# A change to a kernel

A Trainium2 kernel in Tile for eight cores. Each change is traced through the code before it is run; then its result is given, and at the end why.

## The inputs

From the reference program:

~~~python
D_MODEL = 1024
BATCH = 1
SEQ = 1024
DEPTH = 1
HEAD_DIM = 64
QBLK = 128
RMS_EPS = 1e-6
NEG = -1e30
FORCE = 1e30
A_HEADS = 4
A_QK = HEAD_DIM // 2
A_V = HEAD_DIM
B_HEADS = 4
B_KV = 2
B_WINDOW = 128
C_HEADS = 8
C_KV = 2
CMP_LEN = 32
CMP_STRIDE = 16
CMP_HID = 128
SLC_LEN = 64
SLC_TOPN = 8
SLC_QBLK = 64
C_WINDOW = 512
A_W = A_HEADS * A_V
B_W = B_HEADS * HEAD_DIM
C_W = C_HEADS * HEAD_DIM
D_MIX = A_W + B_W + C_W
KV_B = B_KV * HEAD_DIM
KV_C = C_KV * HEAD_DIM
N_GATES = 3 * C_HEADS
SPLIT_SIZES = (A_W, A_W, A_W, A_W, B_W, KV_B, KV_B, B_W, C_W, KV_C, KV_C, KV_C, KV_C, KV_C, KV_C, N_GATES, C_W)
IN_COLS = 4 * A_W + 2 * B_W + 2 * KV_B + 2 * C_W + 6 * KV_C + N_GATES
kernel_name = 'hybrid_diffattn_swa_nsa_parallel_heads'
_drawn_inputs = setup_float32
def setup_float32(seed: int = 0) -> dict:
    key = jax.random.key(0)
    ks = jax.random.split(key, 17)
    f32 = jnp.float32
    nrm = lambda k, shape, sc: jax.random.normal(k, shape, dtype=f32) * sc
    return {
        'x': nrm(ks[0], (BATCH, SEQ, D_MODEL), 1.0),
        'norm_w': 1.0 + nrm(ks[1], (DEPTH, D_MODEL), 0.02),
        'w_in': nrm(ks[2], (DEPTH, D_MODEL, IN_COLS), D_MODEL ** -0.5),
        'w_out': nrm(ks[3], (DEPTH, D_MIX, D_MODEL), D_MIX ** -0.5),
        'diff_lq1': nrm(ks[4], (DEPTH, A_QK), 0.1),
        'diff_lk1': nrm(ks[5], (DEPTH, A_QK), 0.1),
        'diff_lq2': nrm(ks[6], (DEPTH, A_QK), 0.1),
        'diff_lk2': nrm(ks[7], (DEPTH, A_QK), 0.1),
        'diff_subln': 1.0 + nrm(ks[8], (DEPTH, A_V), 0.02),
        'sinks': nrm(ks[9], (DEPTH, B_HEADS), 1.0),
        'cmp_pe_k': nrm(ks[10], (DEPTH, CMP_LEN, HEAD_DIM), 0.1),
        'cmp_pe_v': nrm(ks[11], (DEPTH, CMP_LEN, HEAD_DIM), 0.1),
        'cmp_wk1': nrm(ks[12], (DEPTH, CMP_LEN * HEAD_DIM, CMP_HID), (CMP_LEN * HEAD_DIM) ** -0.5),
        'cmp_wk2': nrm(ks[13], (DEPTH, CMP_HID, HEAD_DIM), CMP_HID ** -0.5),
        'cmp_wv1': nrm(ks[14], (DEPTH, CMP_LEN * HEAD_DIM, CMP_HID), (CMP_LEN * HEAD_DIM) ** -0.5),
        'cmp_wv2': nrm(ks[15], (DEPTH, CMP_HID, HEAD_DIM), CMP_HID ** -0.5),
        'final_norm': 1.0 + nrm(ks[16], (D_MODEL,), 0.02),
    }
def setup_float32(seed=0):
    import zlib
    import numpy as np
    out = dict(_drawn_inputs(seed))
    spreads = {}
    factors = {'norm_w': 4.959,
     'diff_lq1': 4.69,
     'diff_lk1': 5.856,
     'diff_lq2': 8.0,
     'diff_lk2': 8.0,
     'diff_subln': 8.0,
     'sinks': 8.0,
     'cmp_pe_k': 8.0,
     'cmp_pe_v': 4.816,
     'cmp_wk1': 3.094,
     'cmp_wk2': 3.08,
     'final_norm': 2.86}
    for name, (base, spread) in spreads.items():
        noise = np.random.default_rng([zlib.crc32(name.encode()), seed]).standard_normal(out[name].shape)
        drawn = base * np.exp(spread * noise) if base else spread * noise
        out[name] = jnp.asarray(drawn.astype(out[name].dtype))
    for name, factor in factors.items():
        out[name] = (out[name] * factor).astype(out[name].dtype)
    return out
def setup_inputs():
    return {k: jnp.asarray(v).astype(jnp.bfloat16) for k, v in setup_float32(0).items()}
~~~

## The kernel

This version passes the check below. Parts that the changes do not touch are left out, as marked.

~~~python
import numpy as np
from concourse import mybir
import concourse.bass as bass
AF = mybir.ActivationFunctionType
ALU = mybir.AluOpType
AX = mybir.AxisListType
bf16 = mybir.dt.bfloat16
f16 = mybir.dt.float16
f32 = mybir.dt.float32
ALL = [list(range(8))]
BIG = 60000.0
def input_shard_spec():
# ... lines 13 to 15 left out
def _const_masks():
# ... lines 17 to 19 left out
    tri1 = BIG * (f > p)
    tri2 = BIG * (p > f)
    edge1 = BIG * (f <= p)
    edge2 = BIG * (p <= f)
    stair = BIG * ((f - 56) > np.floor((p - 31) / 16.0))
    return np.concatenate([ident, -BIG * ident, tri1, edge1, tri2, edge2, stair], 1).astype(np.float16)
def _const_cmaskT():
    n = np.arange(128)[:, None]
    t = np.arange(1024)[None, :]
    return (BIG * ((16 * n + 31 > t) & (n < 64))).astype(np.float16)
def _const_k():
    t = np.arange(1024)
    out = np.zeros((8, 4, 33, 1024), np.float32)
    for c in range(8):
# ... lines 34 to 36 left out
        out[c, 2, t // 64, t] = -BIG
        tb = np.arange(640) + 512 * (c % 2) - 128
        out[c, 3, 16, :640] = np.where(tb >= 0, _slope(4, c // 2) * tb, -BIG)
# ... lines 40 to 66 left out
VB, GL = 128, 193
F3 = 196
def kernel(tc, ins, outs):
# ... lines 70 to 78 left out
    tm4 = nc.tensor.snap((tpid % 2) * 4)
# ... lines 80 to 84 left out
    with tc.sbuf_pool(name="sb", bufs=1) as sp, tc.sbuf_pool(name="pp", bufs=20) as ppool, \
# ... lines 86 to 93 left out
        dma(out=xk[:], in_=x[0, bass.ds(pid * 128, 128), :])
# ... lines 95 to 102 left out
            dma(out=t[:, :, 0:hi - lo], in_=wv_[:, :, lo:hi])
            return t
        kall = sp.tile([128, 4, 1024], f16, name="kall")
        qall = sp.tile([128, 4, 1024], f16, name="qall")
        kA, kW, kS, kB = (kall[:, i, :] for i in range(4))
        qA, qW, qS, qB = (qall[:, i, :] for i in range(4))
        kC = sp.tile([128, 128], f16, name="kC")
        wqa = wload(0, 256)
        wka = wload(256, 512)
        wva = wload(512, 768)
        ckv = ck_d[bass.ds(pid, 1)].rearrange("o r i t -> (o r) i t")
        wqc0 = wload(1792, 2048)
        dma(out=kall[64:97, :, :], in_=ckv)
        wqc1 = wload(2048, 2304)
# ... lines 117 to 131 left out
        dma(out=kC[64:97, :], in_=ckc_d[bass.ds(pid, 1), :, :].rearrange("o r t -> (o r) t"))
        held["d"].append(dma(out=wc1[:, 1], in_=ins["cmp_wv1"][0].rearrange("(l p) h -> p l h", p=128)))
        xo = sp.tile([128, 1024], bf16, name="xo")
        cfs = sp.tile([128, 68], f32, name="cfs")
        cforce, sinkp = cfs[:, 0:64], cfs[:, 64:68]
        dma(out=cfs[:], in_=cfs_d[bass.ds(pid, 1), :, :].rearrange("o p b -> (o p) b"))
        sinkb = sp.tile([128, 1], bf16, name="sinkb")
        dma(out=sinkb[:], in_=ins["sinks"][0:1, bass.ds(half, 1)].partition_broadcast(128))
# ... lines 140 to 142 left out
        def xload(b):
            dma(out=xo[16 * b:16 * b + 16, :], in_=x[0, bass.ds(pid * 16 + 128 * b, 16), :])
# ... lines 145 to 149 left out
        lq = sp.tile([128, 4, 32], bf16, name="lq")
# ... lines 151 to 153 left out
        for k in range(0, 8, 4):
            for i, (lo, n, off) in enumerate(((0, 256, 768), (256, 256, 1536), (512, 512, 3096))):
                gload(k, lo, n, off)
                if k == 0 and i < 2:
                    for m in range(2):
                        dma(out=lq[:, 2 * i + m, :], in_=ins[lqn[2 * i + m]][0, :].partition_broadcast(128))
# ... lines 160 to 172 left out
        with tc.manual_schedule(engines={ET.PE, ET.DVE, ET.Activation, ET.Pool}):
            eps = sp.tile([128, 1], f32, name="eps")
            nc.vector.memset(eps[:], 1e-6)
            warm = sp.tile([128, 1], f32, name="warm")
# ... lines 177 to 182 stand in the diff
            snd2 = sp.tile([128, 8, F2], f16, name="snd2")
            nc.gpsimd.memset(snd2[64:128, :, 256:384], 0.0)
            nc.gpsimd.memset(snd2[:, :, VS:F2].rearrange("p s (a d) -> p s a d", d=65)[:, :, :, 64:65], 1.0)
            snd3 = sp.tile([128, 8, F3], f16, name="snd3")
            nc.gpsimd.memset(snd3[:, :, VB + 64:VB + 65], 1.0)
            land1 = sp.tile([128, 8, F1], f16, name="land1")
# ... lines 189 to 199 stand in the diff
            nc.gpsimd.memset(VC[:], 0.0)
            nc.gpsimd.memset(VC[0:64, 64:65], 1.0)
            identb = sp.tile([32, 32], bf16, name="identb")
            nc.vector.tensor_copy(identb[:], ident[0:32, 0:32])
# ... lines 204 to 209 left out
            def norm_steps(xin, i, dst):
                st = {}
                def a():
                    junk = sp.tile([128, 1024], bf16, name="junk")
                    nc.scalar.activation(junk[:], xin, AF.Square, scale=1.0 / 32, accum_out=ss[:, i:i + 1])
                def b():
                    if i == 0:
                        nc.scalar.activation(rs[:, i:i + 1], ss[:, i:i + 1], AF.Sqrt, bias=eps[:, 0:1])
                        nc.vector.reciprocal(rs[:, i:i + 1], rs[:, i:i + 1])
                        nc.scalar.activation(warm[:], ss[:, i:i + 1], AF.Exp)
                    else:
                        nc.gpsimd.tensor_scalar(out=rs[:, i:i + 1], in0=ss[:, i:i + 1], scalar1=1e-6, scalar2=None, op0=ALU.add)
                        nc.gpsimd.tensor_tensor(out=rs[:, i:i + 1], in0=rs[:, i:i + 1], in1=mhalf[:, 0:1], op=ALU.pow)
                def c():
                    st["xn"] = sp.tile([128, 1024], f16, name="xn")
                    nc.vector.tensor_scalar(out=st["xn"][:], in0=xin, scalar1=rs[:, i:i + 1], scalar2=None, op0=ALU.mult)
                def d(g):
                    T = p1.tile([128, 4, 128], f16, name="s1")
                    for k in range(4):
                        nc.tensor.transpose(T[:, k, :], st["xn"][:, (4 * g + k) * 128:(4 * g + k + 1) * 128], ident)
                    if g == 0:
                        nc.vector.tensor_tensor(out=dst[:, 0:4, :], in0=T[:],
                                                in1=nwf[:, 0:4].unsqueeze(2).broadcast_to([128, 4, 128]), op=ALU.mult)
                    else:
                        for k in range(4):
                            nc.scalar.mul(dst[:, 4 + k, :], T[:, k, :], nwf[:, 4 + k:5 + k])
                return [a, b, c, lambda: d(0), lambda: d(1)]
            xkT = sp.tile([128, 8, 128], f16, name="xkT")
            for f in norm_steps(xk[:], 0, xkT):
# ... lines 239 to 243 left out
                for k in range(8):
                    nc.tensor.matmul(ps, lhsT=xkT[:, k, :], rhs=wt[:, k, lo:hi], start=(k == 0), stop=(k == 7))
            def share(snd, dst, stream):
                with tc.collective(replica_groups=ALL, shared_outs=[dst], sems=1, stream=stream) as cc:
# ... lines 248 to 255 stand in the diff
                    return len(self.kb[j]) == self.wb + 1 and self.kb[j][0] == k
                def p1(self):
                    self.nm2 = sm.tile([128, 2, 4], f32, name="nm2")
                    self.two = []
                    pieces = []
                    for j in range(self.n):
                        ks = self.kb[j]
                        if len(ks) > 4:
                            self.two.append(j)
                            pieces.append((j, 1, ks[:len(ks) - 4]))
                            ks = ks[len(ks) - 4:]
                        pieces.append((j, 0, ks))
# ... lines 268 to 276 left out
                    def step(es):
                        S = p1.tile([128, 512], f32, name="s1")
                        o = 0
                        runs = []
# ... lines 281 to 288 stand in the diff
                                nc.tensor.matmul(S[:, o + (w_ - 1) * 128:o + w_ * 128], lhsT=negI, rhs=tri1, start=False, stop=True,
                                                 skip_group_check=True)
                            r = runs[-1] if runs else None
                            if r and r[2] == part and r[3] == w_ and r[1] + r[4] == j:
                                r[4] += 1
                            else:
                                runs.append([o, j, part, w_, 1])
                            o += w_ * 128
                        for o, j, part, w_, m in runs:
                            nc.vector.tensor_reduce(out=self.nm2[:, part, j:j + m],
                                                    in_=S[:, o:o + m * w_ * 128].rearrange("p (a c) -> p a c", a=m),
                                                    axis=AX.X, op=ALU.max, negate=True)
                    return [lambda es=es: step(es) for es in banks]
                def m1(self):
                    nm = self.nm2[:, 0, 0:self.n]
                    if self.two:
                        a, b = self.two[0], self.two[-1] + 1
                        nc.vector.tensor_tensor(out=self.nm2[:, 0, a:b], in0=self.nm2[:, 0, a:b], in1=self.nm2[:, 1, a:b], op=ALU.min)
# ... lines 307 to 313 stand in the diff
                    blocks = {}
                    for j in range(self.n):
                        for k in self.kb[j]:
# ... lines 317 to 326 left out
                    def step(es):
                        S = p2.tile([128, 512], f32, name="s2")
                        p = ppool.tile([128, 512], bf16, name="P")
                        o = 0
# ... lines 331 to 337 stand in the diff
                                    nc.tensor.matmul(S[:, o + i * 128:o + i * 128 + 128], lhsT=negI, rhs=tri2, start=False, stop=True,
                                                     skip_group_check=True)
                                if self.edge(j, k):
                                    nc.tensor.matmul(S[:, o + i * 128:o + i * 128 + 128], lhsT=negI, rhs=edge2, start=False, stop=True,
# ... lines 342 to 344 left out
                        nc.scalar.activation(p[:, 0:o], S[:, 0:o], AF.Exp)
                    return [lambda es=es: step(es) for es in banks]
                def pv(self):
                    def step(j):
                        if j == 0:
                            self.acc = pacc.tile([128, 4, 65], f32, name="acc")
                        for k in self.kb[j]:
                            nc.tensor.matmul(self.acc[:, j, :], lhsT=self.P[j, k], rhs=self.V(k),
                                             start=(k == self.kb[j][0]), stop=(k == self.kb[j][-1]))
                    return [lambda j=j: step(j) for j in range(self.n)] + [lambda: self.out(self)]
            def mrow(nm16, q, qbs):
                R = p2.tile([128, 512], f32, name="s2")
                n = len(qbs)
                for j in range(n):
                    nc.tensor.matmul(R[96:97, j * 128:(j + 1) * 128], lhsT=nm16[:, j:j + 1], rhs=ident, start=True, stop=True)
                nc.scalar.copy(q[96:97, qbs[0] * 128:(qbs[0] + n) * 128], R[96:97, 0:n * 128])
            def spread(lst, lo, hi):
                n = len(lst)
                return [(lo + (hi - lo) * (i + 0.5) / n, f) for i, f in enumerate(lst)]
            def run(*groups):
                for _, f in sorted([e for g in groups for e in g], key=lambda e: e[0]):
                    f()
            def stage(cur=None, nxt=None, prev=None, *extra):
                groups = list(extra)
                if cur:
                    groups.append(spread(cur.p2(), 0.0, 0.97))
                if nxt:
                    groups.append(spread(nxt.p1(), 0.0, 0.72))
                    groups.append([(0.74, nxt.m1), (0.86, nxt.m2)])
                if prev:
                    groups.append(spread(prev.pv(), 0.1, 1.0))
                run(*groups)
            gates = land3[:, 1:9, GL:GL + 3]
            oc = sp.tile([128, 8, 64], f32, name="oc")
            och = sp.tile([128, 8, 64], f16, name="och")
            def out_A(u):
                g = slice(u.qbs[0], u.qbs[0] + 4)
                rl = sm.tile([128, 4], f32, name="rl")
                nc.vector.reciprocal(rl[:], u.acc[:, :, 64])
                nc.vector.tensor_tensor(out=oab[:, g, 0:64], in0=u.acc[:, :, 0:64],
                                        in1=rl[:].unsqueeze(2).broadcast_to([128, 4, 64]), op=ALU.mult)
            nsink = sp.tile([128, 4], f32, name="nsink")
# ... lines 387 to 397 stand in the diff
                nc.vector.tensor_tensor(out=oab[:, bass.ds(vm4, 4), 64:128], in0=u.acc[:, :, 0:64],
                                        in1=rl[:].unsqueeze(2).broadcast_to([128, 4, 64]), op=ALU.mult)
            def c_out(acc, qbs, gi, mode, guard=False):
                n = len(qbs)
# ... lines 402 to 408 left out
                nc.vector.tensor_tensor(out=r, in0=r, in1=gates[:, qbs[0]:qbs[0] + n, gi], op=ALU.mult)
                if n == 4:
                    c = slice(qbs[0], qbs[0] + 4)
                    tmp = oc[:, c, :] if mode == "first" else sm.tile([128, 4, 64], f32, name="ct")[:]
                    nc.vector.tensor_tensor(out=tmp, in0=acc[:, :, 0:64], in1=r.unsqueeze(2).broadcast_to([128, 4, 64]), op=ALU.mult)
                    if mode != "first":
                        nc.gpsimd.tensor_tensor(out=(och if mode == "last" else oc)[:, c, :], in0=oc[:, c, :], in1=tmp, op=ALU.add)
                    return
                for j, b in enumerate(qbs):
                    nc.vector.scalar_tensor_tensor(out=(och if mode == "last" else oc)[:, b, :], in0=acc[:, j, 0:64],
                                                   scalar=rl[:, j:j + 1], in1=oc[:, b, :], op0=ALU.mult, op1=ALU.add)
            def vland(t, off):
                return lambda k: t[:, k, off:off + 65]
            def keys(qbs, wb):
                return [list(range(max(0, b - wb), b + 1)) for b in qbs]
            def unit_A(qbs):
                return Unit(kA, qA, qbs, keys(qbs, 8), 8, vland(land1, VA), out_A)
            def unit_W(qbs, mode):
                return Unit(kW, qW, qbs, keys(qbs, 4), 4, vland(land2, VW), lambda u: c_out(u.acc, qbs, 2, mode))
# ... lines 428 to 434 stand in the diff
                def a():
                    mrow(mc[g], qW, qbs)
# ... lines 437 to 443 stand in the diff
                def d():
                    st["acc"] = pacc.tile([128, 4, 65], f32, name="acc")
                    for j in range(4):
                        nc.tensor.matmul(st["acc"][:, j, :], lhsT=st["p"][:, j * 128:(j + 1) * 128], rhs=VC[:], start=True, stop=True)
                def e():
                    c_out(st["acc"], qbs, 0, mode, guard=True)
                return [a, b, d, e]
            XK = sp.tile([128, 1056], f16, name="XK")
            XV = sp.tile([128, 1056], f16, name="XV")
# ... lines 453 to 456 left out
            def compress_steps(i, t):
                def a():
                    nc.vector.tensor_copy(t[0:64, 16:1040].rearrange("p (r t) -> p r t", r=8), land2[64 * i:64 * i + 64, :, 0:128])
                    nc.vector.tensor_copy(t[64:128, 16:1039], t[0:64, 17:1040])
                def b():
                    peT = p2.tile([128, 16], bf16, name="s2")
                    nc.tensor.transpose(peT[:], pe[:, i, :], identb[0:16, 0:16])
                    nc.scalar.copy(t[:, 0:16:2], peT[:, 0:8])
                    nc.scalar.copy(t[:, 1040:1056:2], peT[:, 8:16])
                def c():
                    ps = p2.tile([128, 65], f32, name="s2")
                    for l in range(16):
                        o = slice(0, 64) if l < 8 else slice(1, 65)
                        base = 2 * l if l < 8 else 16 + 2 * l
                        nc.tensor.matmul(ps[:, o], lhsT=wc1[:, i, l, :], rhs=t[:, base:base + 1009:16],
                                         start=(l == 0), stop=True, skip_group_check=True)
                    nc.vector.tensor_copy(hb[:, i:i + 1], ps[:, 0:1])
                    nc.vector.tensor_tensor(out=hb[:, i:i + 1], in0=hb[:, i:i + 1], in1=ps[:, 64:65], op=ALU.add)
                    nc.vector.tensor_scalar(out=z[:, i, 0:63], in0=ps[:, 1:64], scalar1=hb[:, i:i + 1], scalar2=None, op0=ALU.add)
                    nc.scalar.activation(u_[:, i, 0:63], z[:, i, 0:63], AF.Tanh, scale=0.5)
                def d():
                    nc.vector.scalar_tensor_tensor(out=h1[:, i, 0:63], in0=u_[:, i, 0:63], scalar=1.0, in1=z[:, i, 0:63],
                                                   op0=ALU.add, op1=ALU.mult)
                def e():
                    if i == 0:
                        kcp = p2.tile([64, 63], f32, name="s2")
                        nc.tensor.matmul(kcp[:], lhsT=wc2[:, 0:64], rhs=h1[:, 0, 0:63], start=True, stop=True)
                        nc.vector.tensor_scalar(out=kC[0:64, 0:63], in0=kcp[:], scalar1=0.5, scalar2=None, op0=ALU.mult)
                    else:
                        vcp = p2.tile([64, 64], f32, name="s2")
                        nc.tensor.matmul(vcp[0:63, :], lhsT=h1[:, 1, 0:63], rhs=wc2[:, 64:128], start=True, stop=True)
                        nc.vector.tensor_scalar(out=VC[0:63, 0:64], in0=vcp[0:63, :], scalar1=0.5, scalar2=None, op0=ALU.mult)
# ... lines 489 to 497 left out
            def imp_steps():
                st = {}
                def scores(g):
                    SC = p1.tile([128, 4, 64], f32, name="s1")
                    for j in range(4):
                        b = 4 * g + j
                        nc.tensor.matmul(SC[:, j, :], lhsT=qW[0:96, b * 128:(b + 1) * 128], rhs=kC[0:96, 0:64], start=True, stop=False)
                        nc.tensor.matmul(SC[:, j, :], lhsT=negI, rhs=stair[:, 56 - 8 * b:120 - 8 * b], start=False, stop=True)
                    nc.vector.tensor_reduce(out=nmc[:, 4 * g:4 * g + 4], in_=SC[:], axis=AX.X, op=ALU.max, negate=True)
                    if g:
                        nc.vector.tensor_tensor(out=E[:], in0=SC[:], in1=nmc[:, 4:8].unsqueeze(2).broadcast_to([128, 4, 64]), op=ALU.add)
                        nc.scalar.activation(E[:], E[:], AF.Exp)
                    nc.vector.tensor_scalar(out=mc[g][:], in0=nmc[:, 4 * g:4 * g + 4], scalar1=1.0 / 64, scalar2=BIG, op0=ALU.mult, op1=ALU.min)
                def c():
                    nc.vector.tensor_reduce(out=lc[:], in_=E[:], axis=AX.X, op=ALU.add)
                    nc.vector.reciprocal(lc[:], lc[:])
                    nc.vector.tensor_tensor(out=E[:], in0=E[:], in1=lc[:].unsqueeze(2).broadcast_to([128, 4, 64]), op=ALU.mult)
                    Ev = E[:].rearrange("p b n -> p (b n)")
                    nc.vector.scalar_tensor_tensor(out=Ef[:].rearrange("p a i -> p (a i)"), in0=Ev, scalar=1.17549435e-38, in1=Ev,
                                                   op0=ALU.is_ge, op1=ALU.mult)
                def d():
                    impf = imp[:].rearrange("p b j -> p (b j)")
                    nc.vector.tensor_scalar(out=t3[:].rearrange("p b j -> p (b j)"), in0=Ef[:, :, 3], scalar1=0.5, scalar2=None, op0=ALU.mult)
                    nc.vector.tensor_tensor(out=impf, in0=Ef[:, :, 0], in1=Ef[:, :, 1], op=ALU.add)
                    nc.vector.tensor_tensor(out=impf, in0=impf, in1=Ef[:, :, 2], op=ALU.add)
                    nc.vector.tensor_tensor(out=imp[:], in0=imp[:], in1=t3[:], op=ALU.add)
                    release("o", nc.vector.tensor_tensor(out=imp[:, :, 1:16], in0=imp[:, :, 1:16], in1=t3[:, :, 0:15], op=ALU.add))
                    with tc.collective(replica_groups=ALL, shared_outs=[impr[:]], sems=1, stream="d") as cc:
                        (recv,) = cc.sems
# ... lines 527 to 532 stand in the diff
                a0 = impr[:, bass.ds(vg4, 1), :].rearrange("p o f -> p (o f)")
                a1 = impr[:, bass.ds(vg4 + 1, 1), :].rearrange("p o f -> p (o f)")
                a2 = impr[:, bass.ds(vg4 + 2, 1), :].rearrange("p o f -> p (o f)")
                a3 = impr[:, bass.ds(vg4 + 3, 1), :].rearrange("p o f -> p (o f)")
                nc.vector.tensor_tensor(out=scf, in0=a0, in1=a1, op=ALU.add)
                nc.vector.tensor_tensor(out=scf, in0=scf, in1=a2, op=ALU.add)
                nc.vector.tensor_tensor(out=scf, in0=scf, in1=a3, op=ALU.add)
                nc.vector.tensor_tensor(out=scf, in0=scf, in1=cforce, op=ALU.add)
                m8 = sp.tile([128, 4, 8], f32, name="m8")
                rp = sp.tile([128, 4, 16], f32, name="rp")
                for j in range(4):
                    nc.vector.max(m8[:, j, :], sc[:, j, :])
# ... lines 545 to 550 stand in the diff
                nc.vector.tensor_copy(qS[64:80, 512:1024], U[64:80, :])
            def ab_exchange():
                with tc.collective(replica_groups=ALL, shared_outs=[rab[:]], sems=1, stream="e") as cc:
                    (recv,) = cc.sems
                    cc.remote_dma_broadcast_einops(rab[:], oab[:], remote_sem=recv, rearrange="R (S p) b f -> S (b p) R f")
                    cc.wait_inc(recv, 16, acquire=[rab[:]])
            rab = sp.tile([128, 8, 128], f16, name="rab")
            def kcopies():
                nc.vector.tensor_copy(qW[0:64, :].rearrange("p (r t) -> p r t", r=8), land2[0:64, :, 256:384])
# ... lines 560 to 562 left out
            def bcopies():
                nc.vector.tensor_copy(kB[0:64, 0:640].rearrange("p (r t) -> p r t", r=5), land3[64:128, bass.ds(vm4, 5), 0:128])
                nc.vector.tensor_copy(qB[0:64, 0:512].rearrange("p (r t) -> p r t", r=4), land3[0:64, bass.ds(vm4 + 1, 4), 0:128])
# ... lines 566 to 568 left out
            A0, A1 = unit_A([0, 1, 2, 3]), unit_A([4, 5, 6, 7])
            W0, W1 = unit_W([0, 1, 2, 3], "first"), unit_W([4, 5, 6, 7], "mid")
            S0 = unit_S([0, 1, 2, 3], "last")
            S1a, S1b = unit_S([4, 5], "last"), unit_S([6, 7], "last")
# ... lines 573 to 578 left out
            for s in range(4):
                nc.vector.tensor_scalar(out=snd1[0:32, s::4, 0:128], in0=psq[32 * s:32 * s + 32, :, :], scalar1=32.0 ** -0.5,
                                        scalar2=None, op0=ALU.mult)
# ... lines 582 to 587 left out
            for b in range(2):
# ... lines 589 to 591 left out
                for a in range(2):
                    o, i_ = snd2[0:64, 4 * b + a:4 * b + 4:2, 256:384], ps[64 * a:64 * a + 64]
                    if b:
                        nc.vector.tensor_scalar(out=o, in0=i_, scalar1=0.125, scalar2=None, op0=ALU.mult)
# ... lines 596 to 608 left out
            for f in A0.p1():
# ... lines 610 to 628 left out
            for hh in range(2):
                for r in range(2):
                    nc.vector.tensor_scalar(out=s3[0:64, :, hh, r, 0:128], in0=ps[64 * hh:64 * hh + 64, 0:2, :], scalar1=0.125,
                                            scalar2=None, op0=ALU.mult)
# ... lines 633 to 638 left out
            for g in range(2):
                nc.vector.tensor_copy(snd3[:, 4 * g:4 * g + 4, VB:VB + 64],
                                      ps[:, 64 * g:64 * g + 64].unsqueeze(1).broadcast_to([128, 4, 64]))
            eg = sp.tile([128, 24], f32, name="eg")
            nc.scalar.activation(eg[:], ps[:, 128:152], AF.Exp, scale=-1.0)
            nc.vector.tensor_scalar(out=eg[:], in0=eg[:], scalar1=1.0, scalar2=None, op0=ALU.add)
            nc.vector.reciprocal(eg[:], eg[:])
            release("d", nc.vector.tensor_copy(snd3[:, :, GL:GL + 3], eg[:].rearrange("p (s i) -> p s i", s=8)))
            share(snd3[:], land3[:, 1:9, :], "c")
            xoT = sp.tile([128, 8, 128], f16, name="xoT")
            G = sp.tile([128, 1024], f16, name="G")
            gu = sp.tile([128, 1024], f32, name="gu")
            nlam = sp.tile([128, 1], f32, name="nlam")
            y = sp.tile([128, 1024], f16, name="y")
            yT = sp.tile([128, 8, 128], f16, name="yT")
# ... lines 654 to 668 stand in the diff
                    GP = pj.tile([128, 512], f32, name="pj")
                    def mm(ks):
                        for k in ks:
                            nc.tensor.matmul(GP[:], lhsT=xoT[:, k, :], rhs=gw[:, k, c], start=(k == 0), stop=(k == 7))
                    def act():
                        nc.scalar.activation(gu[:, c], GP[:], AF.Tanh, scale=0.5)
                        nc.vector.scalar_tensor_tensor(out=gu[:, c], in0=gu[:, c], scalar=1.0, in1=GP[:], op0=ALU.add, op1=ALU.mult)
                    return [lambda i=i: mm(range(2 * i, 2 * i + 2)) for i in range(4)] + [act]
                def fin():
                    nc.gpsimd.tensor_scalar(out=G[:, 256:1024], in0=gu[:, 256:1024], scalar1=0.5, scalar2=None, op0=ALU.mult)
                    sub4 = sp.tile([128, 64], f32, name="sub4")
                    nc.gpsimd.tensor_scalar(out=sub4[:], in0=sub[:], scalar1=0.4, scalar2=None, op0=ALU.mult)
                    nc.gpsimd.tensor_tensor(out=G[:, 0:256].rearrange("p (h d) -> p h d", h=4), in0=gu[:, 0:256].rearrange("p (h d) -> p h d", h=4),
                                            in1=sub4[:].unsqueeze(1).broadcast_to([128, 4, 64]), op=ALU.mult)
                return half(0) + half(1) + [fin]
            def a_combine():
                nc.vector.scalar_tensor_tensor(out=oa[:], in0=ra[:, :, 1, 0:64], scalar=nlam[:, 0:1], in1=ra[:, :, 0, 0:64],
                                               op0=ALU.mult, op1=ALU.add)
                sq = sp.tile([128, 4, 64], f32, name="sq")
                nc.gpsimd.tensor_tensor(out=sq[:], in0=oa[:], in1=oa[:], op=ALU.mult)
                sa = sp.tile([128, 4], f32, name="sa")
                nc.vector.tensor_reduce(out=sa[:], in_=sq[:], axis=AX.X, op=ALU.add)
                nc.gpsimd.tensor_scalar(out=sa[:], in0=sa[:], scalar1=1.0 / 64, scalar2=1e-6, op0=ALU.mult, op1=ALU.add)
                nc.gpsimd.tensor_tensor(out=sa[:], in0=sa[:], in1=mhalf[:], op=ALU.pow)
                nc.gpsimd.tensor_tensor(out=oa[:], in0=oa[:], in1=sa[:].unsqueeze(2).broadcast_to([128, 4, 64]), op=ALU.mult)
                nc.gpsimd.tensor_tensor(out=y[:, 0:256].rearrange("p (h d) -> p h d", h=4), in0=oa[:],
                                        in1=G[:, 0:256].rearrange("p (h d) -> p h d", h=4), op=ALU.mult)
                for h in range(2):
                    pr = slice(64 * h, 64 * h + 64)
                    nc.gpsimd.tensor_tensor(out=y[pr, 256:512].rearrange("p (h d) -> p h d", h=4), in0=ra[pr, :, h, 64:128],
                                            in1=G[pr, 256:512].rearrange("p (h d) -> p h d", h=4), op=ALU.mult)
            def a_project():
                T = p1.tile([128, 8, 128], f16, name="s1")
                for k in range(4):
                    nc.tensor.transpose(T[:, k, :], y[:, k * 128:(k + 1) * 128], ident)
                nc.vector.tensor_copy(yT[:, 0:4, :], T[:, 0:4, :])
                identB = sp.tile([128, 128], bf16, name="identB")
                nc.gpsimd.tensor_copy(identB[:], ident)
                for n in range(2):
                    c = slice(n * 512, (n + 1) * 512)
                    o = pj.tile([128, 512], f32, name="pj")
                    nc.tensor.matmul(o[:], lhsT=identB[:], rhs=xo[:, c], start=True, stop=True)
                    for k in range(4):
                        nc.tensor.matmul(o[:], lhsT=yT[:, k, :], rhs=wo[:, k, c], start=False, stop=True, skip_group_check=True)
                    O.append(o)
# ... lines 714 to 720 left out
            def c_exchange(lo, n):
                pr = slice(16 * lo, 16 * (lo + n))
                with tc.collective(replica_groups=ALL, shared_outs=[rc[pr]], sems=1, stream=f"c{lo}") as cc:
                    (recv,) = cc.sems
                    cc.remote_dma_broadcast_einops(rc[pr], och[:, lo:lo + n, :], remote_sem=recv, rearrange="R (S p) b f -> S (b p) R f")
                    cc.wait_inc(recv, 16, acquire=[rc[pr]])
            def finish_steps(lo, n):
                m = 16 * n
                pr = slice(16 * lo, 16 * lo + m)
                def a():
                    nc.vector.tensor_tensor(out=y[pr, 512:1024], in0=rc[pr].rearrange("p r f -> p (r f)"), in1=G[pr, 512:1024], op=ALU.mult)
                    T = p1.tile([128, 8, 128], f16, name="s1")
                    for k in range(4):
                        nc.tensor.transpose(T[:, k, 0:m], y[pr, 512 + k * 128:512 + (k + 1) * 128], ident[pr, pr])
                    nc.vector.tensor_copy(yT[:, 4:8, pr], T[:, 0:4, 0:m])
                def b(i):
                    c = slice(i * 512, (i + 1) * 512)
                    for k in range(4, 8):
                        nc.tensor.matmul(O[i][pr, :], lhsT=yT[:, k, pr], rhs=wo[:, k, c], start=False, stop=True, skip_group_check=True)
                    nc.scalar.activation(fj[pr, c], O[i][pr, :], AF.Square, scale=1.0 / 32, accum_out=fs[pr, i:i + 1])
                    nc.vector.tensor_tensor(out=fo[pr, c], in0=O[i][pr, :], in1=fn[pr, c], op=ALU.mult)
                def d():
                    nc.vector.scalar_tensor_tensor(out=fs[pr, 2:3], in0=fs[pr, 0:1], scalar=1e-6, in1=fs[pr, 1:2], op0=ALU.add, op1=ALU.add)
                    nc.gpsimd.tensor_tensor(out=fs[pr, 3:4], in0=fs[pr, 2:3], in1=mhalf[pr, 0:1], op=ALU.pow)
                def e():
                    nc.vector.tensor_scalar(out=yo[pr, 0:512], in0=fo[pr, 0:512], scalar1=fs[pr, 3:4], scalar2=None, op0=ALU.mult)
# ... lines 747 to 751 left out
                    with tc.collective(replica_groups=ALL, shared_outs=[ev[pr]], sems=1, stream=f"e{lo}") as cc:
                        (recv,) = cc.sems
                        cc.remote_dma_broadcast_einops(ev[pr], yo[pr], remote_sem=recv, repeat="R p f -> S p R f")
# ... lines 755 to 758 left out
            def pipe(cur, mid, nxt, prev, *extra):
                groups = [[(lo + (hi - lo) * (i + 0.5) / len(st), f) for i, f in enumerate(st)] for st, lo, hi in extra]
                if cur:
                    groups.append(spread(cur.p2(), 0.0, 1.0))
                if mid:
                    groups.append([(0.0, mid.m1), (0.3, mid.m2)])
                if nxt:
                    groups.append(spread(nxt.p1(), 0.0, 1.0))
                if prev:
                    groups.append(spread(prev.pv(), 0.1, 1.0))
                run(*groups)
# ... lines 770 to 793 stand in the diff
~~~

## The check

Each version is built for the chip and then run in the instruction-level simulator with its race detector on. The run must end, and the outputs must be finite and agree with the reference within bounds. A version can fail by a data race, a semaphore race, a deadlock, NaN or inf, wrong values, a read of memory that it has not written, or a refusal by the build. The simulator fills memory that was never written with NaN and refuses most reads of bytes that still belong to an earlier tile. Tile gives a tile its slot at its first write; tiles of one tag take their slots in the order in which the code first writes them, while other ready work may be reordered; a deadlock over slots is found when the kernel is built. The race detector takes semaphore waits and drains, with what follows from them, as order. Queue order serves between TensorE's matmuls and transposes, except in the row-tile case below; on another engine it does not order a compute instruction's write after an earlier compute instruction's read, whatever the distance. It also counts as data races, when nothing orders them, two engines on one PSUM bank and 32-partition quadrant, reads included; two matmuls from different row tiles of one tiling mode into one bank and quadrant; and two Pool instructions in which different Q7 cores both read or both write the same 16 partitions, the cores being counted from each operand's start partition. A wait on an engine's compute instruction covers its earlier compute instructions. Most reads of SBUF or PSUM bytes last written under another tensor's name are refused, padding included.

## Change 1, to the kernel above

~~~diff
--- before.py
+++ after.py
@@ -177,6 +177,7 @@
             nc.scalar.activation(warm[:], eps[:], AF.Sqrt)
             mhalf = sp.tile([128, 4], f32, name="mhalf")
             nc.gpsimd.memset(mhalf[:], -0.5)
+            nc.gpsimd.memset(kall[96:128, :, :], 0.0)
             snd1 = sp.tile([128, 8, F1], f16, name="snd1")
             nc.gpsimd.memset(snd1[64:128, :, 0:128], 0.0)
             nc.gpsimd.memset(snd1[:, :, VA + 64:F1], 1.0)
@@ -189,11 +190,12 @@
             land2 = sp.tile([128, 8, F2], f16, name="land2")
             land3 = sp.tile([128, 9, F3], f16, name="land3")
             nc.gpsimd.memset(land3[:, 0, :], 0.0)
-            nc.vector.memset(qall[64:96, :, :], 1.0)
+            nc.vector.memset(qall[64:128, :, :], 1.0)
             nc.vector.memset(qS[64:80, 0:512], 0.0)
             nc.gpsimd.memset(kA[32:64, :], 0.0)
             nc.gpsimd.memset(qA[32:64, :], 0.0)
             nc.gpsimd.memset(kC[0:64, :], 0.0)
+            nc.gpsimd.memset(kC[96:128, :], 0.0)
             oab = sp.tile([128, 8, 128], f16, name="oab")
             nc.gpsimd.memset(oab[:, :, 64:128], 0.0)
             VC = sp.tile([128, 65], f16, name="VC")
@@ -248,8 +250,8 @@
                     cc.remote_dma_broadcast_einops(dst, snd, remote_sem=cc.sems[0], rearrange="R p S f -> S p R f")
                     cc.wait_inc(cc.sems[0], 16, acquire=[dst])
             class Unit:
-                def __init__(self, kt, qt, qbs, kb, wb, V, out, fix=None):
-                    self.kt, self.qt, self.qbs, self.kb, self.wb, self.V, self.out, self.fix = kt, qt, qbs, kb, wb, V, out, fix
+                def __init__(self, kt, qt, qbs, kb, wb, V, out, fix=None, post=None):
+                    self.kt, self.qt, self.qbs, self.kb, self.wb, self.V, self.out, self.fix, self.post = kt, qt, qbs, kb, wb, V, out, fix, post
                     self.n = len(qbs)
                     self.P = {}
                 def edge(self, j, k):
@@ -281,8 +283,8 @@
                         for j, part, ks in es:
                             w_ = len(ks)
                             q = self.qbs[j]
-                            nc.tensor.matmul(S[:, o:o + w_ * 128], lhsT=self.qt[0:96, q * 128:(q + 1) * 128],
-                                             rhs=self.kt[0:96, ks[0] * 128:(ks[-1] + 1) * 128], start=True, stop=True)
+                            nc.tensor.matmul(S[:, o:o + w_ * 128], lhsT=self.qt[:, q * 128:(q + 1) * 128],
+                                             rhs=self.kt[:, ks[0] * 128:(ks[-1] + 1) * 128], start=True, stop=True)
                             if self.edge(j, ks[0]):
                                 nc.tensor.matmul(S[:, o:o + 128], lhsT=negI, rhs=edge1, start=False, stop=True, skip_group_check=True)
                             if ks[-1] == self.kb[j][-1]:
@@ -307,7 +309,9 @@
                     self.m16 = sm.tile([128, 4], f16, name="m16")
                     if self.fix:
                         self.fix(self, nm)
-                    nc.vector.tensor_scalar(out=self.m16[:, 0:self.n], in0=nm, scalar1=1.0 / 64, scalar2=BIG, op0=ALU.mult, op1=ALU.min)
+                    nc.vector.tensor_scalar(out=self.m16[:, 0:self.n], in0=nm, scalar1=64.0, scalar2=1.0 / 64, op0=ALU.add, op1=ALU.mult)
+                    if self.post:
+                        self.post(self)
                 def m2(self):
                     mrow(self.m16, self.qt, self.qbs)
                 def p2(self):
@@ -331,7 +335,7 @@
                         for k, js in es:
                             n = len(js) * 128
                             q0 = self.qbs[js[0]] * 128
-                            nc.tensor.matmul(S[:, o:o + n], lhsT=self.kt[0:97, k * 128:(k + 1) * 128], rhs=self.qt[0:97, q0:q0 + n],
+                            nc.tensor.matmul(S[:, o:o + n], lhsT=self.kt[:, k * 128:(k + 1) * 128], rhs=self.qt[:, q0:q0 + n],
                                              start=True, stop=True)
                             for i, j in enumerate(js):
                                 if self.kb[j][-1] == k:
@@ -387,11 +391,12 @@
             es = sp.tile([128, 4], f32, name="es")
             def fix_B(u, nm):
                 nc.vector.tensor_scalar(out=sinkp, in0=sinkp, scalar1=sinkb[:, 0:1], scalar2=None, op0=ALU.add)
-                nc.vector.tensor_scalar(out=nsink[:], in0=sinkp, scalar1=-1.0, scalar2=None, op0=ALU.mult)
+                nc.vector.tensor_scalar(out=nsink[:], in0=sinkp, scalar1=-1.0, scalar2=-64.0, op0=ALU.mult, op1=ALU.add)
                 nc.vector.tensor_tensor(out=nm, in0=nm, in1=nsink[:], op=ALU.min)
-            def out_B(u):
+            def post_B(u):
                 nc.vector.scalar_tensor_tensor(out=es[:], in0=u.m16[:], scalar=64.0, in1=sinkp, op0=ALU.mult, op1=ALU.add)
                 nc.scalar.activation(es[:], es[:], AF.Exp)
+            def out_B(u):
                 rl = sm.tile([128, 4], f32, name="rl")
                 nc.vector.tensor_tensor(out=rl[:], in0=u.acc[:, :, 64], in1=es[:], op=ALU.add)
                 nc.vector.reciprocal(rl[:], rl[:])
@@ -428,7 +433,7 @@
             def unit_S(qbs, mode):
                 return Unit(kS, qS, qbs, keys(qbs, 8), 8, vland(land2, VS), lambda u: c_out(u.acc, qbs, 1, mode))
             Bu = Unit(kB, qB, [0, 1, 2, 3], [[j, j + 1] for j in range(4)], 1,
-                      lambda k: land3[:, bass.ds(tm4 + k, 1), VB:VB + 65].rearrange("p o f -> p (o f)"), out_B, fix_B)
+                      lambda k: land3[:, bass.ds(tm4 + k, 1), VB:VB + 65].rearrange("p o f -> p (o f)"), out_B, fix_B, post_B)
             def cmp_steps(g, mode):
                 qbs = [4 * g + j for j in range(4)]
                 st = {}
@@ -437,7 +442,7 @@
                 def b():
                     S = p2.tile([128, 512], f32, name="s2")
                     c = slice(g * 512, (g + 1) * 512)
-                    nc.tensor.matmul(S[:], lhsT=kC[0:97, :], rhs=qW[0:97, c], start=True, stop=False)
+                    nc.tensor.matmul(S[:], lhsT=kC[:], rhs=qW[:, c], start=True, stop=False)
                     nc.tensor.matmul(S[:], lhsT=negI, rhs=cmt[:, c], start=False, stop=True)
                     st["p"] = ppool.tile([128, 512], bf16, name="P")
                     nc.scalar.activation(st["p"][:], S[:], AF.Exp)
@@ -527,6 +532,7 @@
                         cc.remote_dma_broadcast_einops(impr[:], imp[:].rearrange("p b j -> p (b j)"), remote_sem=recv, repeat="R p f -> S p R f")
                         cc.wait_inc(recv, 16, acquire=[impr[:]])
                 return [lambda: scores(1), c, d, lambda: scores(0)]
+            sst = {}
             def selection():
                 sc = sp.tile([128, 4, 16], f32, name="sc")
                 scf = sc[:].rearrange("p b j -> p (b j)")
@@ -545,6 +551,9 @@
                     nc.vector.match_replace(rp[:, j, :], m8[:, j, :], sc[:, j, :], 3e38)
                 un = sp.tile([128, 4, 16], f16, name="un")
                 nc.vector.tensor_scalar(out=un[:], in0=rp[:], scalar1=2e38, scalar2=BIG, op0=ALU.is_lt, op1=ALU.mult)
+                sst["un"] = un
+            def selection_b():
+                un = sst["un"]
                 U = p2.tile([128, 512], f16, name="s2")
                 for j in range(4):
                     nc.tensor.transpose(U[64:80, j * 128:(j + 1) * 128], un[:, j, :], ident)
@@ -654,15 +663,20 @@
             oa = sp.tile([128, 4, 64], f32, name="oa")
             ra = rab[:].rearrange("p (h m) f -> p h m f", m=2)
             O = []
-            def lam():
-                lp = sp.tile([128, 2, 32], f32, name="lp")
-                nc.gpsimd.tensor_tensor(out=lp[:, 0, :], in0=lq[:, 0, :], in1=lq[:, 1, :], op=ALU.mult)
-                nc.gpsimd.tensor_tensor(out=lp[:, 1, :], in0=lq[:, 2, :], in1=lq[:, 3, :], op=ALU.mult)
-                ls = sp.tile([128, 2], f32, name="ls")
-                nc.vector.tensor_reduce(out=ls[:], in_=lp[:], axis=AX.X, op=ALU.add)
-                nc.scalar.activation(ls[:], ls[:], AF.Exp)
-                nc.vector.tensor_tensor(out=nlam[:], in0=ls[:, 1:2], in1=ls[:, 0:1], op=ALU.subtract)
-                nc.vector.tensor_scalar(out=nlam[:], in0=nlam[:], scalar1=-0.2, scalar2=None, op0=ALU.add)
+            lp = sp.tile([128, 2, 32], f32, name="lp")
+            ls = sp.tile([128, 2], f32, name="ls")
+            def lam_steps():
+                def a():
+                    nc.gpsimd.tensor_tensor(out=lp[:, 0, :], in0=lq[:, 0, :], in1=lq[:, 1, :], op=ALU.mult)
+                    nc.gpsimd.tensor_tensor(out=lp[:, 1, :], in0=lq[:, 2, :], in1=lq[:, 3, :], op=ALU.mult)
+                def b():
+                    nc.vector.tensor_reduce(out=ls[:], in_=lp[:], axis=AX.X, op=ALU.add)
+                def c():
+                    nc.scalar.activation(ls[:], ls[:], AF.Exp)
+                def d():
+                    nc.vector.tensor_tensor(out=nlam[:], in0=ls[:, 1:2], in1=ls[:, 0:1], op=ALU.subtract)
+                    nc.vector.tensor_scalar(out=nlam[:], in0=nlam[:], scalar1=-0.2, scalar2=None, op0=ALU.add)
+                return [a, b, c, d]
             def gate_steps():
                 def half(n):
                     c = slice(n * 512, (n + 1) * 512)
@@ -770,24 +784,24 @@
             A0.m1()
             pipe(None, None, A1, None, ([A0.m2], 0.2, 0.3), ([kcopies], 0.5, 0.5))
             pipe(A0, A1, W0, None, ([bcopies], 0.9, 0.9))
-            pipe(A1, W0, Bu, A0, (compress_steps(0, XK), 0.0, 0.8), (norm_steps(xo[:], 1, xoT), 0.0, 0.9))
-            pipe(W0, Bu, S0, A1, (imp_steps(), 0.0, 0.7), (compress_steps(1, XV), 0.2, 1.0))
+            kc_, vc_ = compress_steps(0, XK), compress_steps(1, XV)
+            pipe(A1, W0, Bu, A0, (kc_, 0.0, 0.8), (norm_steps(xo[:], 1, xoT), 0.0, 0.9), (vc_[:2], 0.6, 0.9))
+            im = imp_steps()
+            pipe(W0, Bu, S0, A1, (im[:3], 0.0, 0.4), (im[3:], 0.7, 0.8), (vc_[2:4], 0.1, 0.5), (vc_[4:], 0.6, 0.6), (lam_steps(), 0.2, 1.0))
             gs = gate_steps()
             c0s, c1s = cmp_steps(0, "mid"), cmp_steps(1, "first")
-            pipe(Bu, S0, W1, None, (c1s[:2], 0.1, 0.4), (c0s[:2], 0.3, 0.6), (W0.pv(), 0.1, 0.6),
-                 (c1s[2:], 0.65, 0.7), (c0s[2:], 0.9, 1.0), (gs[:5], 0.3, 1.0))
-            run([(0, selection)])
-            pipe(S0, W1, S1a, Bu, (gs[5:], 0.2, 1.0), ([lam], 0.5, 0.5))
+            pipe(Bu, S0, W1, W0, (c0s[:2], 0.1, 0.4), ([selection, selection_b], 0.2, 1.1), (gs[:5], 0.2, 0.9))
+            run(spread(c1s[:1], 0, 0))
+            pipe(S0, None, S1a, None, ([c1s[1]], 0.1, 0.1), ([W1.m1], 0.0, 0.0), ([W1.m2], 0.35, 0.35), (c1s[2:], 0.2, 0.3), (c0s[2:], 0.4, 0.5),
+                 (gs[5:], 0.2, 1.0), (Bu.pv(), 0.6, 1.0))
             ab_exchange()
             pipe(W1, S1a, S1b, S0)
             c_exchange(0, 4)
-            pipe(S1a, S1b, None, W1, ([a_combine], 0.5, 0.5))
+            pipe(S1a, S1b, None, None, (W1.pv(), 0.0, 0.3), ([a_combine], 0.4, 0.4))
             fs0 = finish_steps(0, 4)
-            pipe(S1b, None, None, None, (S1a.pv(), 0.0, 0.3), ([lambda: c_exchange(4, 2)], 0.35, 0.35),
-                 ([a_project], 0.4, 0.4), (fs0, 0.6, 1.0))
+            pipe(S1b, None, None, None, (S1a.pv(), 0.0, 0.3), ([lambda: c_exchange(4, 2)], 0.35, 0.35))
             run(spread(S1b.pv(), 0, 1))
             c_exchange(6, 2)
-            for f in finish_steps(4, 2):
+            a_project()
+            for f in fs0 + finish_steps(4, 2) + finish_steps(6, 2):
                 f()
-            for f in finish_steps(6, 2):
-                f()
~~~

### Trace

1. The diff, hunk by hunk.
   - H1: Pool memset of `kall[96:128, :, :]` to 0.
   - H2: qall memset widened from 64:96 to 64:128 with 1.0; Pool memset of `kC[96:128, :]` to 0.
   - H3: `Unit` gains `post`.
   - H4: p1 matmul contracts all 128 rows instead of 96.
   - H5: m16 becomes (nm + 64)/64, the BIG clamp goes, and `post` is called.
   - H6: p2 matmul goes from 97 rows to 128.
   - H7: nsink gets −64; es moves to `post_B`.
   - H8: Bu passes `post_B`.
   - H9: cmp matmul goes from 97 rows to 128.
   - H10, H11: selection is split, with `un` passed through `sst`.
   - H12: lam is split into four steps; lp and ls are hoisted.
   - H13: the pipes at the end are reordered.

2. What does row 96 mean? `mrow` writes `q[96:97, ...]` with m16. `post_B` recovers the maximum as `scalar=64.0` times m16. In p2, q row 96 times k row 96 must therefore give 64·m16 = −max, so k row 96 must hold 64. The line that sets it in `_const_k` is left out. The array has 33 rows, and row 32 of them lands on partition 64 + 32 = 96.

3. The new p1 arithmetic follows from that. q row 96 is 1.0 from H2 until m2 overwrites it, and k row 96 = 64 adds 64 to every score. Then nm = −(max + 64), and (nm + 64)/64 = −max/64. In `fix_B`, min(−max − 64, −sink − 64) is consistent. Rows 97 to 127 contribute 1·0. The design holds only if k row 96 still holds 64 when p1 and p2 run.

4. Who writes k row 96 last? The printed order is:
   - `dma(out=kall[64:97, :, :], in_=ckv)`, among the loads;
   - much later, inside `with tc.manual_schedule(...)`, `nc.gpsimd.memset(kall[96:128, :, :], 0.0)`.

   Both touch partition 96, all four planes, columns 0 to 1023. Tile tracks write-after-write in the order the code issues accesses, so the memset waits for the DMA and then lands. This is ordered, so it is no race. It leaves 0 in partition 96 of kA, kW, kS and kB.

5. Could anything restore it? The printed later writes to these planes are `kA[32:64, :]` and the copy into `kB[0:64, 0:640]`. Some copy lines are left out, but none printed reaches row 96. The only printed source of constants for that row is the DMA, now overwritten.

6. The same question for kC: `dma(out=kC[64:97, :], ...)` precedes `nc.gpsimd.memset(kC[96:128, :], 0.0)`. Row 96 of kC is zeroed too, so the compressed branch loses its −max term as well.

7. Following the zero through p1 and p2. In p1 the row adds 1.0·0, so nm = −max and m16 = (64 − max)/64. In p2 the row adds m16·0 = 0. The exponent is the raw score with no maximum subtracted: `nc.scalar.activation(p[:, 0:o], S[:, 0:o], AF.Exp)`.

8. How large are raw scores? For kB, row 16 is `np.where(tb >= 0, _slope(4, c // 2) * tb, -BIG)`, an unshifted position term. `_slope` is not printed; with the usual 2^(−8(i+1)/n), head 0 has slope 0.25, and tb reaches 512 + 511 = 1023 on odd cores, giving about 255. Without relying on that helper: norm_w is scaled by about 4.96, so projected q and k have a spread near 5, and a scaled 64-wide dot product has a spread near 25. Over a million scores, values above 89 are expected. float32 exp overflows near 88.7, and bf16 P has the same exponent range, so P receives inf.

9. From inf to the outputs: `pv` multiplies P by V with mixed signs and by the ones column. acc[:, j, 64] becomes inf, its reciprocal is 0, and inf·0 is NaN in `out_A` or `out_B`. Less extreme rows would stay finite and normalise correctly, so the damage depends on the row, but the overflowing rows are sure to exist.

10. Are the moved reads of q row 96 safe? W1.p1 runs in the Bu pipe and needs ones in qW[96, 512:1024]. `run(spread(c1s[:1], 0, 0))`, which writes that row, comes after the pipe. c1s[1] reads it at 0.1, and W1.m2 rewrites it at 0.35, before W1.p2 in the next pipe. c0s[0] writes columns 0 to 511 only after W0.p2 ran in the previous pipe. S1b.p1 reads qS blocks 6 and 7 while S1a.m2 writes blocks 4 and 5. These hold.

11. Is the selection ready? S1a.p1 needs `qS[64:80, 512:1024]`. `selection_b` sits at 0.2 + 0.9·0.75 = 0.875 of the Bu pipe, and S1a.p1 is in the next one. `un` is stored by selection at 0.425, before it is read.

12. Do the slots of P stall? The largest holds are about 7 to 8 tiles for A1 plus 3 for W0, and later about 6 for W1 with about 4 each for S0 and S1a, against `bufs=20`. The accumulators in the S0 pipe run c1 at 0.2 to 0.3, c0 at 0.4 to 0.5 and Bu from 0.6, each released before the next. No cycle shows.

13. Output order: c0 "mid" follows W0 "first" on oc blocks 0 to 3, since W0.pv is in the Bu pipe and c0's last step is in the S0 pipe. c1 "first" precedes W1 "mid". lam's step b follows a, and nlam precedes `a_combine`. Operands starting at 96 with 32 partitions, or at 64 with 64, stay inside the tensors.

14. Weighing: the reordering traces clean. The two Pool memsets are ordered after the constant DMAs and erase the 64 in partition 96 on every schedule. The exponentials then run without their maximum. Overflow to inf is met first, in an early `p2` Exp, and finite wrong values would be the milder alternative. The forecast is inf or NaN.

Verdict before the run: it produces NaN or inf (chance of passing: 6 in 100).

### Result

The version produced NaN or inf.

~~~text
concourse.bass_interp.WorkerFailure: Worker process crashed during simulation: 1 (exit code 1), 2 (exit code 1), 3 (exit code 1), 5 (exit code 1), 7 (exit code 1)
Worker 1 raised bass_rust.NonfiniteError: dt.float32@s2_586_set:[[512, 128], [1, 512]]_acted has 201 nonfinite elements, 0.30670166015625%
(The other workers' errors are in this exception's `raised`, and on stderr.)
~~~

## Trying a fix

Steps 4 and 6 found this. Worker 1's `s2_586` is a `p2`-pool score tile passed to Exp: 201 of 512 × 128 elements, 0.3067%, matching step 8's overflow. The repair must zero `kall` and `kC` rows 96 to 127 before their constant DMAs refill row 96.

~~~diff
--- before.py
+++ after.py
@@ -105,7 +105,9 @@
         kall = sp.tile([128, 4, 1024], f16, name="kall")
         qall = sp.tile([128, 4, 1024], f16, name="qall")
+        nc.gpsimd.memset(kall[96:128, :, :], 0.0)
         kA, kW, kS, kB = (kall[:, i, :] for i in range(4))
         qA, qW, qS, qB = (qall[:, i, :] for i in range(4))
         kC = sp.tile([128, 128], f16, name="kC")
+        nc.gpsimd.memset(kC[96:128, :], 0.0)
         wqa = wload(0, 256)
         wka = wload(256, 512)
@@ -178,5 +180,4 @@
             mhalf = sp.tile([128, 4], f32, name="mhalf")
             nc.gpsimd.memset(mhalf[:], -0.5)
-            nc.gpsimd.memset(kall[96:128, :, :], 0.0)
             snd1 = sp.tile([128, 8, F1], f16, name="snd1")
             nc.gpsimd.memset(snd1[64:128, :, 0:128], 0.0)
@@ -196,5 +197,4 @@
             nc.gpsimd.memset(qA[32:64, :], 0.0)
             nc.gpsimd.memset(kC[0:64, :], 0.0)
-            nc.gpsimd.memset(kC[96:128, :], 0.0)
             oab = sp.tile([128, 8, 128], f16, name="oab")
             nc.gpsimd.memset(oab[:, :, 64:128], 0.0)
~~~

Each DMA now waits for its memset and lands last, so row 96 carries the constant while rows 97 to 127 stay zero. The 64 added in `p1` then cancels in `m1`, and `p2` subtracts the maximum. No tile or semaphore is added by hand. The memsets now stand outside `manual_schedule`, a small risk, since they wait for nothing. A fault in the reordered pipes, hidden by the early overflow, is the larger risk. Chance of passing: 86 in 100.

The patched version passed the check.

The run confirms that the patched version passes all of the check. It was not run on a chip, and neither memset's move was tested alone, so the `kC` one is not proven separately. The patch cures the fault: the DMAs land last on row 96, and the 128-row contraction and the reordering stay. It gives up the start of those two DMAs before their memsets. That row 96 holds 64 rests on left-out lines.

## Why change 1 failed

The rule is that of two writes to the same bytes, Tile keeps the order in which the code issues them, so the later one decides the value. Before the change `p1` read rows 0 to 95, while `p2` and the compressed branch read rows 0 to 96. Nothing read the rows above, so no memset was needed to clear them, and none touched row 96. The lost constant is a fault of arithmetic, so a chip would be harmed too: the same zeros feed the same Exp.

The trace in hindsight. The forecast was right, for the right cause. Step 4 decided it; steps 6 and 7 carried it on to kC and the Exp, and the patched version's pass agrees with them and with the verdict of steps 10 to 13 on the reordering.

Step 9 is false where it says "Less extreme rows would stay finite and normalise correctly". In Bu, post_B sets es to exp(64·m16 + sink), while the unshifted P needs exp(sink); so its rows are normalised wrongly unless m16 is 0.

The 64 in steps 2 and 3 and the slope in step 8 are inferred, because the lines that set them are left out, and step 12's tile counts rest on left-out packing. In the printed code the only activations over all 128 partitions of an f32 `s2` score tile are the Exp calls, so on worker 1 the overflow was reported at the Exp, before step 9's NaN. Whether a unit's p2 or the compressed branch owns that tile is not shown, so step 14's "early `p2` Exp" stays unpinned.

To carry over. When a matmul is widened to more contraction rows and a memset is added to clear the new ones, check whether the memset's partition range overlaps a row that an earlier load fills, and which of the two writes comes last.
